# A change to a kernel

A Trainium2 kernel in Tile. Each change is traced through the code before it is run; then its result is given, and at the end why.

## The inputs

From the reference program:

~~~python
D_MODEL = 2048
BATCH = 1
SEQ = 256
DEPTH = 1
N_MIXERS = 3
HEAD_DIM = 64
N_HEADS = D_MODEL // HEAD_DIM
BRANCH = N_HEADS * HEAD_DIM
N_KV_A = N_HEADS // 8
KV_A = N_KV_A * HEAD_DIM
WINDOW = 128
BLOCK = 128
NORM_EPS = 1e-6
NEG = -1e30
A_COLS = BRANCH + 2 * KV_A + BRANCH
B_COLS = 4 * BRANCH
C_COLS = 4 * BRANCH + N_HEADS
HEAD_DIM_2 = 128
MOBA_HEADS = 8
MOBA_BLOCK = 256
MOBA_TOPK = 3
DSA_HEADS = 8
IDX_HEADS = 16
IDX_DIM = 64
DSA_TOPK_MAX = 256
D_FF = 4 * D_MODEL
ROPE_THETA = 10000.0
Q_CHUNK = 32
RMS_EPS = 1e-6
MOBA_W = MOBA_HEADS * HEAD_DIM_2
DSA_W = DSA_HEADS * HEAD_DIM_2
IN_SIZES = (3 * MOBA_W, 3 * DSA_W, IDX_HEADS * IDX_DIM, IDX_DIM, IDX_HEADS, D_MODEL, D_MODEL)
D_IN = 3 * MOBA_W + 3 * DSA_W + IDX_HEADS * IDX_DIM + IDX_DIM + IDX_HEADS + 2 * D_MODEL
_drawn_inputs = setup_inputs
def setup_inputs(seed=0):
    out = dict(first_inputs(seed))
    for name, value in second_inputs(seed + 1).items():
        if name != "x":
            out[name + "_2"] = value
    return out
def setup_inputs(seed=0):
    import zlib
    import numpy as np
    out = dict(_drawn_inputs(seed))
    spreads = {}
    factors = {'g_post': 2.715,
     'g_pre_mix_2': 2.948,
     'g_post_mix_2': 65.128,
     'g_pre_ffn_2': 69.134,
     'g_post_ffn_2': 120.921}
    for name, (base, spread) in spreads.items():
        noise = np.random.default_rng([zlib.crc32(name.encode()), seed]).standard_normal(out[name].shape)
        drawn = base * np.exp(spread * noise) if base else spread * noise
        out[name] = __import__('jax').numpy.asarray(drawn.astype(out[name].dtype))
    for name, factor in factors.items():
        out[name] = (out[name] * factor).astype(out[name].dtype)
    return out
~~~

## The kernel

This version passes the check below. Parts that the changes do not touch are left out, as marked.

~~~python
import contextlib
import math
import numpy as np
import concourse.bacc as bacc
import concourse.bass as bass
import concourse.tile as tile
from concourse import mybir
from concourse.bass_utils import run_bass_kernel_spmd
F32 = mybir.dt.float32
F32R = mybir.dt.float32r
AF = mybir.ActivationFunctionType
ALU = mybir.AluOpType
AX = mybir.AxisListType
PSUM = bass.MemoryType.PSUM
DRAM = bass.MemoryType.DRAM
T = 256
ADA_RATE = 0.32
GATE_RATE = 0.75
D = 2048
KT = D // 128
NEG = -1e30
SENT = -3e38
EPS = 1e-6
D_FF = 8192
FF_ROUND = 1024
N_ROUND = D_FF // FF_ROUND
SWA_SLOPES = [float(np.float32(2.0) ** np.float32(-8.0 * (i + 1) / 32)) for i in range(32)]
W2_UNITS = {"qi": [6144, 6656],
            "dsa": [(3072 + 512 * h, 4096 + 512 * h, 5120 + 512 * h) for h in range(2)],
            "moba": [(512 * h, 1024 + 512 * h, 2048 + 512 * h) for h in range(2)],
            "ga": [7248 + 512 * j for j in range(4)],
            "gb": [9296 + 512 * j for j in range(4)]}
def _build(nc, tc, I, OUT, top):
    def pool(es, name, bufs, **kw):
        return es.enter_context(tc.tile_pool(name=name, bufs=bufs, **kw))
    pc = pool(top, "pc", 1)
# ... lines 37 to 42 left out
    ptr = pool(top, "ptr", 3, space=PSUM)
    patt = pool(top, "patt", 1, space=PSUM)
    V, A, G, PE = nc.vector, nc.scalar, nc.gpsimd, nc.tensor
    def const(name, shape):
        t = pc.tile(shape, F32, name=name)
        nc.sync.dma_start(t, I[name])
        return t
    def bank(p, name):
        return p.tile([128, 512], F32, name=name)
    def half_tile(slot):
        return pht.tile([128, 2, 8, T], F32R, name=slot)
    def lhs(ht, hl, k, t):
        return ht[k // 8][:, hl, k % 8, t * 128:(t + 1) * 128]
    def split(src, shape, tag, pl):
        wh = pl.tile(shape, F32R, name="wh" + tag)
        wl = pl.tile(shape, F32R, name="wl" + tag)
        A.activation(wh, src, AF.Copy)
        V.tensor_tensor(wl, src, wh.bitcast(F32), op=ALU.subtract)
        return wh, wl
    def mm3(ps, ht, k, t, wh, wl, start, stop):
        PE.matmul(ps, lhs(ht, 0, k, t), wh, start=start, stop=False)
        PE.matmul(ps, lhs(ht, 0, k, t), wl, start=False, stop=False)
        PE.matmul(ps, lhs(ht, 1, k, t), wh, start=False, stop=stop)
    side, urgent = [], []
    def step(gens):
        while gens:
            try:
                next(gens[0])
                return
            except StopIteration:
                gens.pop(0)
    def drain(gens):
        while gens:
            step(gens)
    extra = []
    nsplit = [0]
    def split_pool():
        nsplit[0] += 1
        return extra[0] if extra and nsplit[0] % 9 >= 5 else psp
    def unit(w, u, ht, done, k0=0, nk=16, rate=0.0, lag=0, before=None, pace=0):
        ps = [bank(pacc, "acc") for _ in range(2)]
        parts = []
        due = 0.0
        nh = nk // 2
        def mms(t, n):
            wh, wl = parts[n]
            for kk in range(2):
                k = 2 * n + kk
                mm3(ps[t], ht, k0 + k, t, wh[:, kk], wl[:, kk], k == 0, k == nk - 1)
            if n == nh - 1:
                done(t, ps[t])
        for n in range(nh + lag):
            if n < nh:
                if n % 2 == 0:
                    if before:
                        before(n // 2)
                    rw = praw.tile([128, 4, 512], F32, name="rw")
                    src = w[u, n // 2].rearrange("p (k f) -> p k f", k=4)
                    if before and n == 0:
                        nc.sync.dma_start(rw[:, 0:2], src[:, 0:2])
                        nc.sync.dma_start(rw[:, 2:4], src[:, 2:4])
                    else:
                        nc.sync.dma_start(rw, src)
                parts.append(split(rw[:, 2 * (n % 2):2 * (n % 2) + 2], [128, 2, 512], "", split_pool()))
                mms(0, n)
            if n >= lag:
                mms(1, n - lag)
            for _ in range(pace):
                step(urgent)
            due += rate
            while due >= 1.0:
                step(side)
                due -= 1.0
    def evict_split(ht, k, t, src, n, scale=1.0):
        h = ht[k // 8]
        kk = k % 8
        oh = h[:, 0, kk:kk + n, t * 128:(t + 1) * 128]
        ol = h[:, 1, kk:kk + n, t * 128:(t + 1) * 128]
        A.activation(oh, src, AF.Copy, scale=scale)
        if scale == 1.0:
            V.tensor_tensor(ol, src, oh.bitcast(F32), op=ALU.subtract)
        else:
            V.scalar_tensor_tensor(ol, src, scale, oh.bitcast(F32), op0=ALU.mult, op1=ALU.subtract)
    def v3(ap, n=4):
        return ap.rearrange("p (k f) -> p k f", k=n)
    def to_operand(ht, k, t, nat, scale=1.0):
        tr = bank(ptr, "tr")
        for i in range(4):
            PE.transpose(tr[:, i * 128:(i + 1) * 128], nat[:, i * 128:(i + 1) * 128], ident)
        evict_split(ht, k, t, v3(tr), 4, scale)
    def rstd(ss, name):
        v = pst.tile([128, 1], F32, name=name + "v")
        r = pst.tile([128, 1], F32, name=name + "r")
        V.tensor_scalar(v, ss, 1.0 / D, EPS, op0=ALU.mult, op1=ALU.add)
        G.tensor_tensor(r, v, mhalf, op=ALU.pow)
        return r
    def scalar_of(src, c, name):
        o = pst.tile([128, 1], F32, name=name)
        V.tensor_scalar(o, src, c, None, op0=ALU.mult)
        return o
    mhalf = pc.tile([128, 1], F32, name="mhalf")
    V.memset(mhalf, -0.5)
    ones = pc.tile([128, 128], F32, name="ones")
    V.memset(ones, 1.0)
    gpre = const("gpre", [128, KT])
    P1 = contextlib.ExitStack()
    pada = pool(P1, "pada", 3)
    pa = pool(P1, "pa", 1)
    hA = [half_tile("A"), half_tile("B")]
    def load_xT(c):
        xr = pa.tile([128, 4, T], F32, name="xr", bufs=2)
        nc.sync.dma_start(xr, I["xT"][:, 4 * c:4 * c + 4])
        for i in range(4):
            k = 4 * c + i
            g = gpre[:, k:k + 1]
            oh = hA[k // 8][:, 0, k % 8]
            A.activation(oh, xr[:, i], AF.Copy, scale=g)
            V.scalar_tensor_tensor(hA[k // 8][:, 1, k % 8], xr[:, i], g, oh.bitcast(F32),
                                   op0=ALU.mult, op1=ALU.subtract)
    kv = [None, None]
    def keep(t, ps):
        kv[t] = ps
    unit(I["win1"], 0, hA, keep, before=load_xT)
    ident = const("ident", [128, 128])
    cT = const("cT", [128, KT])
    bT = const("bT", [128, 4, KT])
    gmixT = const("gmixT", [128, KT])
    gffnT = const("gffnT", [128, KT])
    distM = [const("dist0", [128, 128]), const("dist1", [128, 256])]
    causal = [const("caus0", [128, 128]), const("caus1", [128, 256])]
    sinkb = pc.tile([128, 32], F32, name="sinkb")
    nc.sync.dma_start(sinkb, I["sinks"][:].partition_broadcast(128))
    rope128 = const("rope128", [128, 2, 2, 64])
    rope64 = const("rope64", [128, 2, 2, 32])
    cs = pc.tile([128, KT], F32, name="cs")
    A.activation(cs, cT, AF.Tanh, scale=0.5)
    V.scalar_tensor_tensor(cs, cs, 1.0, cT, op0=ALU.add, op1=ALU.mult)
    V.tensor_scalar(cs, cs, 0.5, None, op0=ALU.mult)
    class AdaPool:
        def __init__(self, p):
            self.p = p
        def raw(self):
            return self.p.tile([128, 1024], F32, name="araw")
        def acc(self):
            return self.p.tile([128, 1024], F32, name="aacc", bufs=1)
        def row(self):
            return self.p.tile([128, 512], F32, name="arow", bufs=1)
    class AdaSlot:
        def __init__(self, slot):
            self.t = pht.tile([128, 4, 1024], F32, name=slot)
            self.n = 0
        def raw(self):
            self.n += 1
            return self.t[:, self.n % 3]
        def acc(self):
            return self.t[:, 3]
    ring = [AdaPool(pada)]
    def ada_sum(piece):
        acc = ring[0].acc()
        for k in range(KT):
            rw = ring[0].raw()
            nc.sync.dma_start(rw, I["wada"][piece, k])
            if k == 0:
                V.tensor_scalar(acc, rw, cs[:, k:k + 1], None, op0=ALU.mult)
            else:
                V.scalar_tensor_tensor(acc, rw, cs[:, k:k + 1], acc, op0=ALU.mult, op1=ALU.add)
            yield acc
    def ada_cols(first, p, out, which):
        for acc in ada_sum(first + p):
            yield
        ps = bank(ptr, "tr")
        for i in range(8):
            PE.matmul(ps[:, i:i + 1], acc[:, i * 128:(i + 1) * 128], ones[:, 0:1], start=True, stop=True)
        V.tensor_tensor(out[:, 8 * p:8 * p + 8], ps[:, 0:8], bT[:, which, 8 * p:8 * p + 8], op=ALU.add)
    def ada_rows(first, out, brow, grow):
        for p in range(2):
            for acc in ada_sum(first + p):
                yield
            for i in range(2):
                c0 = p * 1024 + i * 512
                br = ring[0].row()
                nc.sync.dma_start(br, brow[c0:c0 + 512].partition_broadcast(128))
                ps = bank(ptr, "tr")
                PE.matmul(ps, ones, acc[:, i * 512:(i + 1) * 512], start=True, stop=True)
                V.tensor_tensor(out[:, c0:c0 + 512], ps, br, op=ALU.add)
                gr = ring[0].row()
                nc.sync.dma_start(gr, grow[c0:c0 + 512].partition_broadcast(128))
                V.tensor_tensor(out[:, c0:c0 + 512], out[:, c0:c0 + 512], gr, op=ALU.mult)
    shT = [pc.tile([128, KT], F32, name=f"shT{i}") for i in range(2)]
    scT = [pc.tile([128, KT], F32, name=f"scT{i}") for i in range(2)]
    gains = [gmixT, gffnT]
    def ada_gain(i):
        V.scalar_tensor_tensor(scT[i], scT[i], 1.0, gains[i], op0=ALU.add, op1=ALU.mult)
        return
        yield
    side += [ada_cols(2, 0, scT[0], 1), ada_cols(2, 1, scT[0], 1), ada_gain(0), ada_cols(0, 0, shT[0], 0)]
    px = pool(P1, "px", 1)
    rr = []
    for t in range(2):
        ssx = pst.tile([128, 2], F32, name="ssx")
        for c in range(2):
            xs = px.tile([128, 1024], F32, name="xs")
            nc.sync.dma_start(xs, I["x"][t * 128:(t + 1) * 128, c * 1024:(c + 1) * 1024])
            A.activation(xs, xs, AF.Square, accum_out=ssx[:, c:c + 1])
        ss = pst.tile([128, 1], F32, name="ss")
        V.tensor_tensor(ss, ssx[:, 0:1], ssx[:, 1:2], op=ALU.add)
        r = rstd(ss, f"x{t}")
        rr.append((r, scalar_of(r, 0.125, f"xe{t}"), scalar_of(r, 0.5, f"xh{t}")))
    kTd = pa.tile([128, 4, T], F32, name="kTd")
    vn = pa.tile([128, 2, 256], F32, name="vn")
    for t in range(2):
        kn = pa.tile([128, 4, 2, 64], F32, name="kn")
# ... lines 255 to 257 left out
        tr = bank(ptr, "tr")
# ... lines 259 to 261 left out
    def swa_group(g, qTs, os):
        snk = sinkb[:, 8 * g:8 * g + 8]
        for t in range(2):
            nk = 128 * (t + 1)
            nb = t + 1
            mx = pst.tile([128, 8], F32, name="mx")
            den = pst.tile([128, 8], F32, name="den")
            es = pst.tile([128, 8], F32, name="es")
            po = bank(patt, "att")
            for hf in range(2):
                s = pa.tile([128, 4, 256], F32, name="s", bufs=2)
                sv = s[:, :, 0:nk]
                hs = slice(4 * hf, 4 * hf + 4)
                sps = [bank(ptr, "tr") for e in range(2)]
                for i in range(2):
                    for e in range(2):
                        PE.matmul(sps[e][:, i * nk:(i + 1) * nk], qTs[t][64 * e:64 * e + 64, 2 * hf + i],
                                  kTd[64 * e:64 * e + 64, g, 0:nk], start=True, stop=True)
                for i in range(2):
                    for e in range(2):
                        h = 2 * i + e
                        V.scalar_tensor_tensor(s[:, h, 0:nk], distM[t], -SWA_SLOPES[8 * g + 4 * hf + h],
                                               sps[e][:, i * nk:(i + 1) * nk], op0=ALU.mult, op1=ALU.add)
                yield
                V.tensor_reduce(mx[:, hs], sv, axis=AX.X, op=ALU.max)
                V.tensor_tensor(mx[:, hs], mx[:, hs], snk[:, hs], op=ALU.max)
                V.tensor_scalar(mx[:, hs], mx[:, hs], -1.0, None, op0=ALU.mult)
                for h in range(4):
                    hh = 4 * hf + h
                    A.activation(s[:, h, 0:nk], s[:, h, 0:nk], AF.Exp, bias=mx[:, hh:hh + 1],
                                 accum_out=den[:, hh:hh + 1])
                yield
                blocks = [(h, b) for h in range(4) for b in range(nb)]
                for b0 in range(0, len(blocks), 4):
                    tr = bank(ptr, "tr")
                    for i, (h, b) in enumerate(blocks[b0:b0 + 4]):
                        PE.transpose(tr[:, i * 128:(i + 1) * 128], s[:, h, b * 128:(b + 1) * 128], ident)
                    pT = pa.tile([128, 4, 128], F32, name="pT", bufs=2)
                    A.activation(pT, v3(tr), AF.Copy)
                    for i, (h, b) in enumerate(blocks[b0:b0 + 4]):
                        hh = 4 * hf + h
                        PE.matmul(po[:, hh * 64:(hh + 1) * 64], pT[:, i], vn[:, b, g * 64:(g + 1) * 64],
                                  start=b == 0, stop=b == nb - 1)
                    yield
            V.tensor_tensor(es, snk, mx, op=ALU.add)
            A.activation(es, es, AF.Exp)
            V.tensor_tensor(den, den, es, op=ALU.add)
            V.reciprocal(den, den)
            o = pa.tile([128, 512], F32, name="o", bufs=2)
            V.tensor_tensor(o.rearrange("p (h d) -> p h d", h=8), po.rearrange("p (h d) -> p h d", h=8),
                            den[:, :, None].to_broadcast([128, 8, 64]), op=ALU.mult)
            os.append(o)
            yield
    gA = [half_tile("C"), half_tile("D")]
    for g in range(4):
        qTs = [None, None]
        def q_done(t, ps):
            qn = pa.tile([128, 512], F32, name="qn", bufs=1)
            A.activation(qn, ps, AF.Copy, scale=rr[t][1])
            tr = bank(ptr, "tr")
            for p in range(4):
                PE.transpose(tr[:, p * 128:(p + 1) * 128], qn[:, p * 128:(p + 1) * 128], ident)
            qTs[t] = pa.tile([128, 4, 128], F32, name=f"qT{t}")
            A.activation(qTs[t], v3(tr), AF.Copy)
        unit(I["win1"], 1 + g, hA, q_done, rate=0.75)
        os = []
        urgent.append(swa_group(g, qTs, os))
        def z_done(t, ps):
            drain(urgent)
            tz = pa.tile([128, 512], F32, name="tz")
            A.activation(tz, ps, AF.Tanh, scale=rr[t][2])
            V.scalar_tensor_tensor(tz, tz, 1.0, os[t], op0=ALU.add, op1=ALU.mult)
            V.scalar_tensor_tensor(tz, ps, rr[t][2], tz, op0=ALU.mult, op1=ALU.mult)
            to_operand(gA, 4 * g, t, tz)
        unit(I["win1"], 5 + g, hA, z_done, rate=0.75, pace=2)
    drain(side)
    P1.close()
    def project_and_norm(es, w, ht, grow, xsrc, xdst, i, slots, first):
        with contextlib.ExitStack() as es:
            px = pool(es, "px", 1)
            yn = [px.tile([128, D], F32, name=f"yn{t}") for t in range(2)]
            ssy = [pst.tile([128, 4], F32, name=f"ssy{t}") for t in range(2)]
            out = [None, half_tile(slots[1])]
            if first:
                ring[0] = AdaSlot(slots[0])
                side.append(first)
            for j in range(4):
                if j == 3:
                    drain(side)
                    out[0] = half_tile(slots[0])
                    extra.append(spx)
                    nsplit[0] = -1
                def done(t, ps):
                    cc = slice(j * 512, (j + 1) * 512)
                    junk = pst.tile([128, 512], F32, name="junk", bufs=1)
                    A.activation(junk, ps, AF.Square, accum_out=ssy[t][:, j:j + 1])
                    if j == 3:
                        ss = pst.tile([128, 1], F32, name="ss")
                        V.tensor_reduce(ss, ssy[t], axis=AX.X, op=ALU.add)
                        r = rstd(ss, "y")
                    V.tensor_tensor(yn[t][:, cc], ps, grow[:, cc], op=ALU.mult)
                    if j == 3:
                        finish(t, r)
                def finish(t, r):
                    rows = slice(t * 128, (t + 1) * 128)
                    ss2 = pst.tile([128, 4], F32, name="ss2")
                    for c in range(4):
                        cc = slice(c * 512, (c + 1) * 512)
                        xp = px.tile([128, 512], F32, name="xp", bufs=4)
# ... lines 371 to 374 left out
                    ss = pst.tile([128, 1], F32, name="ss")
                    V.tensor_reduce(ss, ss2, axis=AX.X, op=ALU.add)
                    r = rstd(ss, "h")
                    dg = px.tile([128, 128], F32, name="diag")
                    A.activation(dg, ident, AF.Copy, scale=r)
                    for c in range(4):
# ... lines 381 to 383 left out
                        for k in range(4):
                            PE.matmul(tr[:, k * 128:(k + 1) * 128], xp[:, k * 128:(k + 1) * 128], dg,
                                      start=True, stop=True)
                        tmp = px.tile([128, 4, 128], F32, name="ntmp", bufs=1)
                        for k in range(4):
                            kk = 4 * c + k
                            src = tr[:, k * 128:(k + 1) * 128]
                            if k % 2:
                                V.tensor_scalar(tmp[:, k], src, scT[i][:, kk:kk + 1], shT[i][:, kk:kk + 1],
                                                op0=ALU.mult, op1=ALU.add)
                            else:
                                A.activation(tmp[:, k], src, AF.Identity, scale=scT[i][:, kk:kk + 1],
                                             bias=shT[i][:, kk:kk + 1])
                        evict_split(out, 4 * c, t, tmp, 4)
                xps = []
                unit(w, j, ht, done, lag=LAG if j == 3 else 0, rate=0.67 if first and j < 3 else 0.0)
        return out
    xsave = pdr.tile([T, D], F32, name="xsave")
    LAG = 7
    PX = contextlib.ExitStack()
    spx = pool(PX, "spx", 4, side="right")
    with contextlib.ExitStack() as P2:
        p2 = pool(P2, "p2", 1)
        grow = p2.tile([128, D], F32, name="gpost")
        nc.sync.dma_start(grow, I["gpost"][:].partition_broadcast(128))
        hT = project_and_norm(P2, I["wout1"], gA, grow, I["x"], xsave, 0, "AB", ada_cols(0, 1, shT[0], 0))
    def rope(pl, ps, t, tab, nh, half):
        c = tab[:, t, 0][:, None, :]
        sn = tab[:, t, 1][:, None, :]
        fa = pl.tile([128, 512], F32, name="ra", bufs=1)
        fb = pl.tile([128, 512], F32, name="rb", bufs=1)
        n = nh * 2 * half
        a = fa[:, 0:n].rearrange("p (h e d) -> p h e d", h=nh, e=2)
        b = fb[:, 0:n].rearrange("p (h e d) -> p h e d", h=nh, e=2)
        src = ps.rearrange("p (h e d) -> p h e d", h=nh, e=2)
        sh = [128, nh, half]
        for e in range(2):
            V.tensor_tensor(a[:, :, e], src[:, :, e], c.to_broadcast(sh), op=ALU.mult)
            V.tensor_tensor(b[:, :, e], src[:, :, 1 - e], sn.to_broadcast(sh), op=ALU.mult)
        V.tensor_tensor(a[:, :, 0], a[:, :, 0], b[:, :, 0], op=ALU.subtract)
        V.tensor_tensor(a[:, :, 1], a[:, :, 1], b[:, :, 1], op=ALU.add)
        return fa[:, 0:n]
    def transposed(out, nat):
        tr = bank(ptr, "tr")
        for p in range(4):
            PE.transpose(tr[:, p * 128:(p + 1) * 128], nat[:, p * 128:(p + 1) * 128], ident)
        A.activation(out, v3(tr), AF.Copy)
    def index_unit(j, lag):
        def done(t, ps):
            transposed(qiT[:, 4 * j:4 * j + 4, t * 128:(t + 1) * 128], rope(prp, ps, t, rope64, 8, 32))
        unit(I["win2"], j, hT, done, lag=lag)
    qiT = pht.tile([128, 8, T], F32, name="C")
    with contextlib.ExitStack() as PR:
# ... lines 437 to 441 left out
    PA = contextlib.ExitStack()
    ptz = pool(PA, "ptz", 2, side="right")
    ring[0] = AdaPool(pool(PA, "pada3", 3, side="right"))
    side += [ada_cols(8, 0, scT[1], 3), ada_cols(8, 1, scT[1], 3)]
    with contextlib.ExitStack() as P3a:
        prp = pool(P3a, "prp3", 1)
        pi = prp
        index_unit(1, 0)
        rw = praw.tile([128, KT, 80], F32, name="rw")
        nc.sync.dma_start(rw, I["wki"])
        ps = bank(pacc, "acc")
        for g in range(2):
            wkh, wkl = split(rw[:, 8 * g:8 * g + 8], [128, 8, 80], "", psp)
            for kk in range(8):
                k = 8 * g + kk
                xh, xl = (hT[g][:, e, kk] for e in range(2))
                PE.matmul(ps[0:80, 0:T], wkh[:, kk], xh, start=k == 0, stop=False)
                PE.matmul(ps[0:80, 0:T], wkh[:, kk], xl, start=False, stop=False)
                PE.matmul(ps[0:80, 0:T], wkl[:, kk], xh, start=False, stop=k == KT - 1)
        kw = pi.tile([80, T], F32, name="kw")
        A.activation(kw, ps[0:80, 0:T], AF.Copy)
        kiT = pi.tile([128, T], F32, name="kiT")
        wi = []
        for t in range(2):
# ... lines 466 to 468 left out
            kid = pi.tile([128, 2, 64], F32, name="kid")
            V.tensor_copy(kid, nat[:, None, :].to_broadcast([128, 2, 64]))
            w = pi.tile([128, 16], F32, name=f"wi{t}")
# ... lines 472 to 476 left out
        def index_mask(t):
            nk = 128 * (t + 1)
            hpb = 512 // nk
            sc = pi.tile([128, nk], F32, name=f"sc{t}")
            m = pi.tile([128, nk], F32, name=f"dm{t}")
            dmask.append(m)
            for b in range(8 // hpb):
# ... lines 484 to 489 left out
                for e in range(2):
                    rl = pi.tile([128, 512], F32, name="rl", bufs=2)
# ... lines 492 to 501 left out
            for i in range(8):
                m8 = pst.tile([128, 8], F32, name="m8")
# ... lines 504 to 511 left out
        SC = 128.0 ** -0.5
        pb = pool(P3a, "pb", 1)
        oT = [None, half_tile("D")]
        def attend(mask, qT, kT, vv, kt0):
            for t in range(2):
                nk = 128 * (t + 1)
                hpb = 512 // nk
                s = pb.tile([128, 4, 256], F32, name="s", bufs=2)
                sv = s[:, :, 0:nk]
                mx = pst.tile([128, 4], F32, name="mx4")
                den = pst.tile([128, 4], F32, name="den4")
# ... lines 523 to 544 left out
                for b0 in range(0, len(blocks), 4):
# ... lines 546 to 548 left out
                    pT = pb.tile([128, 4, 128], F32, name="pT", bufs=2)
# ... lines 550 to 557 left out
        def qkv(mask, us, kt0, rate):
            got = {}
            def done(n):
                def f(t, ps):
                    if t == 0:
                        if n == "q" and attending:
                            drain(urgent)
                        shape = [128, 2, 512] if n == "v" else [128, 4, T]
                        got[n] = pb.tile(shape, F32, name=n + "T", bufs=1 + (n == "k"))
                    if n == "v":
                        A.activation(got[n][:, t], ps, AF.Copy)
                    else:
                        transposed(got[n][:, :, t * 128:(t + 1) * 128], rope(prp, ps, t, rope128, 4, 64))
                return f
# ... lines 572 to 579 left out
        for hf in range(2):
            qkv(causal, [8 + 3 * hf + i for i in range(3)], 4 * hf, ADA_RATE)
        drain(side)
        def gate(u, rate, pace=0):
            th = [None, None]
            def done(t, ps):
                th[t] = ptz.tile([128, 512], F32, name=f"th{t}")
                A.activation(th[t], ps, AF.Tanh, scale=0.5)
            unit(I["win2"], u, hT, done, rate=rate, pace=pace)
            return th
        th = gate(14, 0.0, 2)
        drain(urgent)
    pgg = pool(P3, "pgg", 1)
    with contextlib.ExitStack() as P3b:
        pm = pool(P3b, "pm", 1)
        mix = [pm.tile([128, D], F32, name=f"mix{t}") for t in range(2)]
        gg1 = pgg.tile([128, D], F32, name="gg1")
        side.append(ada_rows(4, gg1, I["bgt1"], I["gpmix"]))
        side += [ada_cols(6, 0, shT[1], 2), ada_cols(6, 1, shT[1], 2), ada_gain(1)]
        for j in range(4):
            if j:
                th = gate(14 + j, GATE_RATE)
            unit(I["wmo"], j, oT,
                 lambda t, ps: V.scalar_tensor_tensor(mix[t][:, j * 512:(j + 1) * 512], th[t], 1.0, ps,
                                                      op0=ALU.add, op1=ALU.mult), 0, 8, rate=GATE_RATE)
        mT = [half_tile("C"), None]
        def dsa_out(j, th):
            def done(t, ps):
                m = mix[t][:, j * 512:(j + 1) * 512]
                V.scalar_tensor_tensor(th[t], th[t], 1.0, ps, op0=ALU.add, op1=ALU.mult)
                V.tensor_tensor(m, m, th[t], op=ALU.add)
                to_operand(mT, 4 * j, t, m, 0.5)
            unit(I["wdo"], j, oT, done, 8, 8, rate=GATE_RATE)
        for j in range(2):
            dsa_out(j, gate(18 + j, GATE_RATE))
        ths = [gate(20, GATE_RATE), gate(21, GATE_RATE)]
        mT[1] = half_tile("A")
        for j in range(2, 4):
            dsa_out(j, ths[j - 2])
        drain(side)
    PA.close()
    xsave2 = pdr.tile([T, D], F32, name="xsave2")
    PX = contextlib.ExitStack()
    spx = pool(PX, "spx4", 4, side="right")
    hF = project_and_norm(P3, I["wo"], mT, gg1, xsave, xsave2, 1, "BD", None)
    def ff1_unit(fT, r, j, lag, rate):
        def done(t, ps):
            rl = pft.tile([128, 512], F32, name="rl")
            A.activation(rl, ps, AF.Relu)
            V.scalar_tensor_tensor(rl, ps, 0.0, rl, op0=ALU.max, op1=ALU.mult)
            to_operand(fT, 4 * j, t, rl)
        unit(I["wf1"], 2 * r + j, hF, done, rate=rate, lag=lag)
    fT0 = [half_tile("A")]
    with contextlib.ExitStack() as PF:
# ... lines 634 to 638 left out
    with contextlib.ExitStack() as P5:
        pf = pool(P5, "pf", 1)
        pft = pool(P5, "pft", 2)
        ring[0] = AdaPool(pool(P5, "pada5", 3))
        gg2 = pf.tile([128, D], F32, name="gg2")
        side.append(ada_rows(10, gg2, I["bgt2"], I["gpffn"]))
        facc = [pf.tile([128, D], F32, name=f"facc{t}") for t in range(2)]
        xn = [pf.tile([128, D], F32, name=f"xf{t}") for t in range(2)]
        ssf = [pst.tile([128, 4], F32, name=f"ssf{t}") for t in range(2)]
        def ff1(r):
            fT = [half_tile("AC"[r % 2])] if r else fT0
            for j in range(r == 0, 2):
                ff1_unit(fT, r, j, 0, 0.5)
            return fT
        def ff2(r, fT):
            for j in range(4):
                def done(t, ps):
                    o = facc[t][:, j * 512:(j + 1) * 512]
                    if r == 0:
                        V.tensor_copy(o, ps)
                    else:
                        V.tensor_tensor(o, ps, o, op=ALU.add)
                    if r < N_ROUND - 1:
                        return
                    junk = pst.tile([128, 512], F32, name="junk", bufs=1)
                    A.activation(junk, o, AF.Square, accum_out=ssf[t][:, j:j + 1])
                    if j == 3:
                        ss = pst.tile([128, 1], F32, name="ss")
                        V.tensor_reduce(ss, ssf[t], axis=AX.X, op=ALU.add)
                        rs = rstd(ss, "y")
                    V.tensor_tensor(o, o, gg2[:, j * 512:(j + 1) * 512], op=ALU.mult)
                    if j == 3:
                        output(t, rs)
                unit(I["wf2"], 4 * r + j, fT, done, 0, 8, rate=0.5, lag=3 if r == N_ROUND - 1 and j == 3 else 0)
        def output(t, r):
            for c in range(4):
                cc = slice(c * 512, (c + 1) * 512)
                V.scalar_tensor_tensor(xn[t][:, cc], facc[t][:, cc], r, xn[t][:, cc], op0=ALU.mult, op1=ALU.add)
                nc.sync.dma_start(OUT[t * 128:(t + 1) * 128, cc], xn[t][:, cc])
# ... lines 678 to 685 left out
        ff2(N_ROUND - 1, prev)
def _tiles(w, cols):
    k = w.shape[0]
    out = np.empty((len(cols), k // 512, 128, 2048), np.float32)
    for u, c in enumerate(cols):
        out[u] = w[:, c:c + 512].reshape(k // 512, 4, 128, 512).transpose(0, 2, 1, 3).reshape(k // 512, 128, 2048)
    return out
def _columns(v, n=KT):
    return np.ascontiguousarray(v.reshape(n, 128).T)
def _layout(x, g_pre, g_post, w_in_a, w_out_a, sinks_a, c_2, w_ada_2, b_ada_2, g_pre_mix_2, g_post_mix_2,
            w_in_2, w_moba_out_2, w_dsa_out_2, w_o_2, g_pre_ffn_2, g_post_ffn_2, w_ff1_2, w_ff2_2):
    f = np.float32
    every = list(range(0, D, 512))
    a = {}
    xs = np.asarray(x)[0]
    a["x"] = np.ascontiguousarray(xs)
    a["xT"] = np.ascontiguousarray(xs.T.reshape(KT, 128, T).transpose(1, 0, 2))
    a["gpre"] = _columns(g_pre[0])
    a["gpost"] = g_post[0]
    a["win1"] = _tiles(w_in_a[0], [2048] + every + [2560 + c for c in every])
    a["wout1"] = _tiles(w_out_a[0], every)
    a["sinks"] = sinks_a[0]
    a["cT"] = _columns(c_2[0])
    wada = w_ada_2[0].reshape(KT, 128, 12, 1024)
    a["wada"] = np.ascontiguousarray(wada.transpose(2, 0, 1, 3))
    b = b_ada_2[0].reshape(6, D)
    a["bT"] = np.ascontiguousarray(np.stack([_columns(b[i]) for i in (0, 1, 3, 4)], axis=1))
    a["bgt1"] = b[2]
    a["bgt2"] = b[5]
    a["gmixT"] = _columns(g_pre_mix_2[0])
    a["gffnT"] = _columns(g_pre_ffn_2[0])
    a["gpmix"] = g_post_mix_2[0]
    a["gpffn"] = g_post_ffn_2[0]
    w2 = w_in_2[0]
    cols = list(W2_UNITS["qi"])
    for n in ("dsa", "moba"):
        for u in W2_UNITS[n]:
            cols += list(u)
    cols += W2_UNITS["ga"] + W2_UNITS["gb"]
    a["win2"] = _tiles(w2, cols)
    a["wki"] = np.ascontiguousarray(w2[:, 7168:7248].reshape(KT, 128, 80).transpose(1, 0, 2))
    a["wmo"] = _tiles(w_moba_out_2[0], every)
    a["wdo"] = _tiles(w_dsa_out_2[0], every)
    a["wo"] = _tiles(w_o_2[0], every)
    a["wf1"] = _tiles(w_ff1_2[0], list(range(0, D_FF, 512)))
    w = w_ff2_2[0]
    a["wf2"] = np.concatenate([_tiles(w[r * FF_ROUND:(r + 1) * FF_ROUND], every) for r in range(N_ROUND)])
    a["ident"] = np.eye(128, dtype=f)
    qi = np.arange(128)[:, None]
    kj = np.arange(256)[None, :]
    d1 = (qi + 128 - kj).astype(f)
    bad = f(1e33)
    d1 = np.where((d1 >= 0) & (d1 < 128), d1, bad)
    a["dist1"] = d1.astype(f)
    a["dist0"] = np.ascontiguousarray(d1[:, 128:]).astype(f)
    a["caus0"] = np.where(kj[:, :128] <= qi, 0.0, NEG).astype(f)
    a["caus1"] = np.where(kj <= qi + 128, 0.0, NEG).astype(f)
    for dim in (128, 64):
        half = dim // 2
        inv = np.power(f(10000.0), -np.arange(half, dtype=f) / f(half)).astype(f)
        ang = np.arange(T, dtype=f)[:, None] * inv[None, :]
        tab = np.stack([np.cos(ang), np.sin(ang)], axis=1).astype(f)
        a[f"rope{dim}"] = np.ascontiguousarray(tab.reshape(2, 128, 2, half).transpose(1, 0, 2, 3))
    return {n: np.ascontiguousarray(v) for n, v in a.items()}
_USED = ["x", "g_pre", "g_post", "w_in_a", "w_out_a", "sinks_a", "c_2", "w_ada_2", "b_ada_2", "g_pre_mix_2",
         "g_post_mix_2", "w_in_2", "w_moba_out_2", "w_dsa_out_2", "w_o_2", "g_pre_ffn_2", "g_post_ffn_2",
         "w_ff1_2", "w_ff2_2"]
def kernel(**inputs):
    a = _layout(**{n: np.asarray(inputs[n]) for n in _USED})
    nc = bacc.Bacc("TRN2", target_bir_lowering=False, num_devices=1)
    arrays, I = {}, {}
    for n, v in a.items():
        arrays["in_" + n] = v
        I[n] = nc.dram_tensor("in_" + n, v.shape, mybir.dt.from_np(v.dtype), kind="ExternalInput").ap()
    out = nc.dram_tensor("out_0", (T, D), F32, kind="ExternalOutput").ap()
# ... lines 761 to 766 left out
~~~

## The check

Each version is built for the chip and then run in the instruction-level simulator with its race detector on. The run must end, and the outputs must be finite and agree with the reference within bounds. A version can fail by a data race, a semaphore race, a deadlock, NaN or inf, wrong values, a read of memory that it has not written, or a refusal by the build. The simulator fills memory that was never written with NaN and refuses most reads of bytes that still belong to an earlier tile. Tile gives a tile its slot at its first write; tiles of one tag take their slots in the order in which the code first writes them, while other ready work may be reordered; a deadlock over slots is found when the kernel is built.

## Change 1, to the kernel above

~~~diff
--- before.py
+++ after.py
@@ -14,6 +14,7 @@
 PSUM = bass.MemoryType.PSUM
 DRAM = bass.MemoryType.DRAM
 T = 256
+ADA1_RATE = 0.86
 ADA_RATE = 0.32
 GATE_RATE = 0.75
 D = 2048
@@ -63,7 +64,7 @@
         PE.matmul(ps, lhs(ht, 0, k, t), wh, start=start, stop=False)
         PE.matmul(ps, lhs(ht, 0, k, t), wl, start=False, stop=False)
         PE.matmul(ps, lhs(ht, 1, k, t), wh, start=False, stop=stop)
-    side, urgent = [], []
+    side, urgent, later = [], [], []
     def step(gens):
         while gens:
             try:
@@ -71,6 +72,9 @@
                 return
             except StopIteration:
                 gens.pop(0)
+    def flush():
+        while later:
+            later.pop(0)()
     def drain(gens):
         while gens:
             step(gens)
@@ -92,21 +96,24 @@
             if n == nh - 1:
                 done(t, ps[t])
         for n in range(nh + lag):
+            due_now, later[:] = later[:], []
             if n < nh:
+                use = before(n) if before else None
                 if n % 2 == 0:
-                    if before:
-                        before(n // 2)
                     rw = praw.tile([128, 4, 512], F32, name="rw")
                     src = w[u, n // 2].rearrange("p (k f) -> p k f", k=4)
-                    if before and n == 0:
-                        nc.sync.dma_start(rw[:, 0:2], src[:, 0:2])
-                        nc.sync.dma_start(rw[:, 2:4], src[:, 2:4])
-                    else:
+                    if not before:
                         nc.sync.dma_start(rw, src)
-                parts.append(split(rw[:, 2 * (n % 2):2 * (n % 2) + 2], [128, 2, 512], "", split_pool()))
+                hh = slice(2 * (n % 2), 2 * (n % 2) + 2)
+                if before:
+                    nc.sync.dma_start(rw[:, hh], src[:, hh])
+                    use()
+                parts.append(split(rw[:, hh], [128, 2, 512], "", split_pool()))
                 mms(0, n)
             if n >= lag:
                 mms(1, n - lag)
+            for f in due_now:
+                f()
             for _ in range(pace):
                 step(urgent)
             due += rate
@@ -144,36 +151,42 @@
     V.memset(mhalf, -0.5)
     ones = pc.tile([128, 128], F32, name="ones")
     V.memset(ones, 1.0)
+    warm = pc.tile([128, 1], F32, name="warm")
+    A.activation(warm, ones[:, 0:1], AF.Tanh)
     gpre = const("gpre", [128, KT])
     P1 = contextlib.ExitStack()
     pada = pool(P1, "pada", 3)
     pa = pool(P1, "pa", 1)
     hA = [half_tile("A"), half_tile("B")]
-    def load_xT(c):
-        xr = pa.tile([128, 4, T], F32, name="xr", bufs=2)
-        nc.sync.dma_start(xr, I["xT"][:, 4 * c:4 * c + 4])
-        for i in range(4):
-            k = 4 * c + i
-            g = gpre[:, k:k + 1]
-            oh = hA[k // 8][:, 0, k % 8]
-            A.activation(oh, xr[:, i], AF.Copy, scale=g)
-            V.scalar_tensor_tensor(hA[k // 8][:, 1, k % 8], xr[:, i], g, oh.bitcast(F32),
-                                   op0=ALU.mult, op1=ALU.subtract)
+    def load_xT(n):
+        xr = pa.tile([128, 2, T], F32, name="xr", bufs=4)
+        nc.sync.dma_start(xr, I["xT"][:, 2 * n:2 * n + 2])
+        def use():
+            for i in range(2):
+                k = 2 * n + i
+                g = gpre[:, k:k + 1]
+                oh = hA[k // 8][:, 0, k % 8]
+                A.activation(oh, xr[:, i], AF.Copy, scale=g)
+                V.scalar_tensor_tensor(hA[k // 8][:, 1, k % 8], xr[:, i], g, oh.bitcast(F32),
+                                       op0=ALU.mult, op1=ALU.subtract)
+        return use
     kv = [None, None]
     def keep(t, ps):
         kv[t] = ps
     unit(I["win1"], 0, hA, keep, before=load_xT)
-    ident = const("ident", [128, 128])
-    cT = const("cT", [128, KT])
-    bT = const("bT", [128, 4, KT])
-    gmixT = const("gmixT", [128, KT])
-    gffnT = const("gffnT", [128, KT])
-    distM = [const("dist0", [128, 128]), const("dist1", [128, 256])]
-    causal = [const("caus0", [128, 128]), const("caus1", [128, 256])]
+    first = const("first", [128, 624])
+    second = pc.tile([128, 768], F32, name="second")
+    ident = first[:, 0:128]
+    distM = [first[:, 128:256], first[:, 256:512]]
+    cT = first[:, 512:528]
+    bT = first[:, 528:592].rearrange("p (i k) -> p i k", i=4)
+    gmixT = first[:, 592:608]
+    gffnT = first[:, 608:624]
+    causal = [second[:, 0:128], second[:, 128:384]]
+    rope128 = second[:, 384:640].rearrange("p (t e d) -> p t e d", t=2, e=2)
+    rope64 = second[:, 640:768].rearrange("p (t e d) -> p t e d", t=2, e=2)
     sinkb = pc.tile([128, 32], F32, name="sinkb")
     nc.sync.dma_start(sinkb, I["sinks"][:].partition_broadcast(128))
-    rope128 = const("rope128", [128, 2, 2, 64])
-    rope64 = const("rope64", [128, 2, 2, 32])
     cs = pc.tile([128, KT], F32, name="cs")
     A.activation(cs, cT, AF.Tanh, scale=0.5)
     V.scalar_tensor_tensor(cs, cs, 1.0, cT, op0=ALU.add, op1=ALU.mult)
@@ -207,13 +220,27 @@
             else:
                 V.scalar_tensor_tensor(acc, rw, cs[:, k:k + 1], acc, op0=ALU.mult, op1=ALU.add)
             yield acc
-    def ada_cols(first, p, out, which):
-        for acc in ada_sum(first + p):
+    cols = [pc.tile([128, 2, 2 * KT], F32, name=f"cols{i}") for i in range(2)]
+    scT = [pc.tile([128, KT], F32, name=f"scT{i}") for i in range(2)]
+    shT = [c[:, 0, KT:] for c in cols]
+    gains = [gmixT, gffnT]
+    def ada_cols(i, half, first, last):
+        cb, th = ring[0].acc(), ring[0].raw()
+        nc.sync.dma_start(cb, I["crow"][half * 1024:(half + 1) * 1024].partition_broadcast(128))
+        A.activation(th, cb, AF.Tanh, scale=0.5)
+        V.scalar_tensor_tensor(cb, th, 1.0, cb, op0=ALU.add, op1=ALU.mult)
+        for b in range(first, last):
+            rw = ring[0].raw()
+            nc.sync.dma_start(rw, I["wadaT"][i, half, b])
+            V.scalar_tensor_tensor(rw, rw, 0.5, cb, op0=ALU.mult, op1=ALU.mult, accum_out=cols[i][:, half, b:b + 1])
             yield
-        ps = bank(ptr, "tr")
-        for i in range(8):
-            PE.matmul(ps[:, i:i + 1], acc[:, i * 128:(i + 1) * 128], ones[:, 0:1], start=True, stop=True)
-        V.tensor_tensor(out[:, 8 * p:8 * p + 8], ps[:, 0:8], bT[:, which, 8 * p:8 * p + 8], op=ALU.add)
+    def ada_mod(i):
+        c = cols[i][:, 0]
+        V.tensor_tensor(c, c, cols[i][:, 1], op=ALU.add)
+        V.tensor_tensor(c, c, bT[:, 2 * i:2 * i + 2].rearrange("p i k -> p (i k)"), op=ALU.add)
+        V.scalar_tensor_tensor(scT[i], c[:, 0:KT], 1.0, gains[i], op0=ALU.add, op1=ALU.mult)
+        return
+        yield
     def ada_rows(first, out, brow, grow):
         for p in range(2):
             for acc in ada_sum(first + p):
@@ -228,14 +255,7 @@
                 gr = ring[0].row()
                 nc.sync.dma_start(gr, grow[c0:c0 + 512].partition_broadcast(128))
                 V.tensor_tensor(out[:, c0:c0 + 512], out[:, c0:c0 + 512], gr, op=ALU.mult)
-    shT = [pc.tile([128, KT], F32, name=f"shT{i}") for i in range(2)]
-    scT = [pc.tile([128, KT], F32, name=f"scT{i}") for i in range(2)]
-    gains = [gmixT, gffnT]
-    def ada_gain(i):
-        V.scalar_tensor_tensor(scT[i], scT[i], 1.0, gains[i], op0=ALU.add, op1=ALU.mult)
-        return
-        yield
-    side += [ada_cols(2, 0, scT[0], 1), ada_cols(2, 1, scT[0], 1), ada_gain(0), ada_cols(0, 0, shT[0], 0)]
+    side += [ada_cols(0, 0, 0, 32), ada_cols(0, 1, 0, 16)]
     px = pool(P1, "px", 1)
     rr = []
     for t in range(2):
@@ -323,17 +343,17 @@
                 PE.transpose(tr[:, p * 128:(p + 1) * 128], qn[:, p * 128:(p + 1) * 128], ident)
             qTs[t] = pa.tile([128, 4, 128], F32, name=f"qT{t}")
             A.activation(qTs[t], v3(tr), AF.Copy)
-        unit(I["win1"], 1 + g, hA, q_done, rate=0.75)
+        unit(I["win1"], 1 + g, hA, q_done, rate=ADA1_RATE if g else 0.0)
         os = []
         urgent.append(swa_group(g, qTs, os))
         def z_done(t, ps):
             drain(urgent)
-            tz = pa.tile([128, 512], F32, name="tz")
+            tz = pa.tile([128, 512], F32, name="tz", bufs=2)
             A.activation(tz, ps, AF.Tanh, scale=rr[t][2])
             V.scalar_tensor_tensor(tz, tz, 1.0, os[t], op0=ALU.add, op1=ALU.mult)
             V.scalar_tensor_tensor(tz, ps, rr[t][2], tz, op0=ALU.mult, op1=ALU.mult)
-            to_operand(gA, 4 * g, t, tz)
-        unit(I["win1"], 5 + g, hA, z_done, rate=0.75, pace=2)
+            later.append(lambda: to_operand(gA, 4 * g, t, tz))
+        unit(I["win1"], 5 + g, hA, z_done, rate=ADA1_RATE, pace=2)
     drain(side)
     P1.close()
     def project_and_norm(es, w, ht, grow, xsrc, xdst, i, slots, first):
@@ -344,7 +364,7 @@
             out = [None, half_tile(slots[1])]
             if first:
                 ring[0] = AdaSlot(slots[0])
-                side.append(first)
+                side.extend(first)
             for j in range(4):
                 if j == 3:
                     drain(side)
@@ -398,6 +418,7 @@
                 xps = []
                 unit(w, j, ht, done, lag=LAG if j == 3 else 0, rate=0.67 if first and j < 3 else 0.0)
         return out
+    nc.sync.dma_start(second, I["second"])
     xsave = pdr.tile([T, D], F32, name="xsave")
     LAG = 7
     PX = contextlib.ExitStack()
@@ -406,7 +427,7 @@
         p2 = pool(P2, "p2", 1)
         grow = p2.tile([128, D], F32, name="gpost")
         nc.sync.dma_start(grow, I["gpost"][:].partition_broadcast(128))
-        hT = project_and_norm(P2, I["wout1"], gA, grow, I["x"], xsave, 0, "AB", ada_cols(0, 1, shT[0], 0))
+        hT = project_and_norm(P2, I["wout1"], gA, grow, I["x"], xsave, 0, "AB", [ada_cols(0, 1, 16, 32), ada_mod(0)])
     def rope(pl, ps, t, tab, nh, half):
         c = tab[:, t, 0][:, None, :]
         sn = tab[:, t, 1][:, None, :]
@@ -442,7 +463,7 @@
     PA = contextlib.ExitStack()
     ptz = pool(PA, "ptz", 2, side="right")
     ring[0] = AdaPool(pool(PA, "pada3", 3, side="right"))
-    side += [ada_cols(8, 0, scT[1], 3), ada_cols(8, 1, scT[1], 3)]
+    side.append(ada_cols(1, 0, 0, 32))
     with contextlib.ExitStack() as P3a:
         prp = pool(P3a, "prp3", 1)
         pi = prp
@@ -594,8 +615,7 @@
         pm = pool(P3b, "pm", 1)
         mix = [pm.tile([128, D], F32, name=f"mix{t}") for t in range(2)]
         gg1 = pgg.tile([128, D], F32, name="gg1")
-        side.append(ada_rows(4, gg1, I["bgt1"], I["gpmix"]))
-        side += [ada_cols(6, 0, shT[1], 2), ada_cols(6, 1, shT[1], 2), ada_gain(1)]
+        side += [ada_rows(0, gg1, I["bgt1"], I["gpmix"]), ada_cols(1, 1, 0, 32), ada_mod(1)]
         for j in range(4):
             if j:
                 th = gate(14 + j, GATE_RATE)
@@ -608,7 +628,7 @@
                 m = mix[t][:, j * 512:(j + 1) * 512]
                 V.scalar_tensor_tensor(th[t], th[t], 1.0, ps, op0=ALU.add, op1=ALU.mult)
                 V.tensor_tensor(m, m, th[t], op=ALU.add)
-                to_operand(mT, 4 * j, t, m, 0.5)
+                later.append(lambda: to_operand(mT, 4 * j, t, m, 0.5))
             unit(I["wdo"], j, oT, done, 8, 8, rate=GATE_RATE)
         for j in range(2):
             dsa_out(j, gate(18 + j, GATE_RATE))
@@ -627,7 +647,7 @@
             rl = pft.tile([128, 512], F32, name="rl")
             A.activation(rl, ps, AF.Relu)
             V.scalar_tensor_tensor(rl, ps, 0.0, rl, op0=ALU.max, op1=ALU.mult)
-            to_operand(fT, 4 * j, t, rl)
+            later.append(lambda: to_operand(fT, 4 * j, t, rl))
         unit(I["wf1"], 2 * r + j, hF, done, rate=rate, lag=lag)
     fT0 = [half_tile("A")]
     with contextlib.ExitStack() as PF:
@@ -641,7 +661,7 @@
         pft = pool(P5, "pft", 2)
         ring[0] = AdaPool(pool(P5, "pada5", 3))
         gg2 = pf.tile([128, D], F32, name="gg2")
-        side.append(ada_rows(10, gg2, I["bgt2"], I["gpffn"]))
+        side.append(ada_rows(2, gg2, I["bgt2"], I["gpffn"]))
         facc = [pf.tile([128, D], F32, name=f"facc{t}") for t in range(2)]
         xn = [pf.tile([128, D], F32, name=f"xf{t}") for t in range(2)]
         ssf = [pst.tile([128, 4], F32, name=f"ssf{t}") for t in range(2)]
@@ -705,15 +725,15 @@
     a["win1"] = _tiles(w_in_a[0], [2048] + every + [2560 + c for c in every])
     a["wout1"] = _tiles(w_out_a[0], every)
     a["sinks"] = sinks_a[0]
-    a["cT"] = _columns(c_2[0])
-    wada = w_ada_2[0].reshape(KT, 128, 12, 1024)
-    a["wada"] = np.ascontiguousarray(wada.transpose(2, 0, 1, 3))
+    wada = w_ada_2[0].reshape(D, 6, D)
+    a["wada"] = np.stack([wada[:, i].reshape(KT, 128, 2, 1024)[:, :, p] for i in (2, 5) for p in range(2)])
+    a["wadaT"] = np.stack([np.concatenate([wada[:, i].T.reshape(KT, 128, 2, 1024).transpose(2, 0, 1, 3)
+                                           for i in pair], axis=1) for pair in ((1, 0), (4, 3))])
+    a["crow"] = c_2[0]
     b = b_ada_2[0].reshape(6, D)
-    a["bT"] = np.ascontiguousarray(np.stack([_columns(b[i]) for i in (0, 1, 3, 4)], axis=1))
+    bT = [_columns(b[i]) for i in (1, 0, 4, 3)]
     a["bgt1"] = b[2]
     a["bgt2"] = b[5]
-    a["gmixT"] = _columns(g_pre_mix_2[0])
-    a["gffnT"] = _columns(g_pre_ffn_2[0])
     a["gpmix"] = g_post_mix_2[0]
     a["gpffn"] = g_post_ffn_2[0]
     w2 = w_in_2[0]
@@ -730,22 +750,22 @@
     a["wf1"] = _tiles(w_ff1_2[0], list(range(0, D_FF, 512)))
     w = w_ff2_2[0]
     a["wf2"] = np.concatenate([_tiles(w[r * FF_ROUND:(r + 1) * FF_ROUND], every) for r in range(N_ROUND)])
-    a["ident"] = np.eye(128, dtype=f)
     qi = np.arange(128)[:, None]
     kj = np.arange(256)[None, :]
     d1 = (qi + 128 - kj).astype(f)
     bad = f(1e33)
     d1 = np.where((d1 >= 0) & (d1 < 128), d1, bad)
-    a["dist1"] = d1.astype(f)
-    a["dist0"] = np.ascontiguousarray(d1[:, 128:]).astype(f)
-    a["caus0"] = np.where(kj[:, :128] <= qi, 0.0, NEG).astype(f)
-    a["caus1"] = np.where(kj <= qi + 128, 0.0, NEG).astype(f)
+    d1 = d1.astype(f)
+    a["first"] = np.concatenate([np.eye(128, dtype=f), d1[:, 128:], d1, _columns(c_2[0])] + bT +
+                                [_columns(g_pre_mix_2[0]), _columns(g_pre_ffn_2[0])], axis=1)
+    second = [np.where(kj[:, :128] <= qi, 0.0, NEG).astype(f), np.where(kj <= qi + 128, 0.0, NEG).astype(f)]
     for dim in (128, 64):
         half = dim // 2
         inv = np.power(f(10000.0), -np.arange(half, dtype=f) / f(half)).astype(f)
         ang = np.arange(T, dtype=f)[:, None] * inv[None, :]
         tab = np.stack([np.cos(ang), np.sin(ang)], axis=1).astype(f)
-        a[f"rope{dim}"] = np.ascontiguousarray(tab.reshape(2, 128, 2, half).transpose(1, 0, 2, 3))
+        second.append(tab.reshape(2, 128, 2, half).transpose(1, 0, 2, 3).reshape(128, 4 * half))
+    a["second"] = np.concatenate(second, axis=1)
     return {n: np.ascontiguousarray(v) for n, v in a.items()}
 _USED = ["x", "g_pre", "g_post", "w_in_a", "w_out_a", "sinks_a", "c_2", "w_ada_2", "b_ada_2", "g_pre_mix_2",
          "g_post_mix_2", "w_in_2", "w_moba_out_2", "w_dsa_out_2", "w_o_2", "g_pre_ffn_2", "g_post_ffn_2",
~~~

### Trace

1. The diff, hunk by hunk.
   - `ADA1_RATE = 0.86`: a step rate for `side`.
   - `later` and `flush`: a list of deferred closures, and a helper that empties it.
   - `unit`: `due_now, later[:] = later[:], []` at the start of each trip, `f()` after the matmuls. The raw DMA is halved when `before` is given.
   - `warm`, `load_xT`: a [128,1] tile. `xr` becomes [128,2,256] with 4 slots, loaded per n and consumed by `use()`.
   - `first`, `second`: packed constants of 624 and 768 columns.
   - `ada_cols`, `ada_mod`: columns now come from VectorE row products with `accum_out` into `cols[i]`.
   - SWA loop: new rates, `tz` with 2 slots, `to_operand(gA, ...)` deferred.
   - `project_and_norm`: `side.extend(first)`, then a DMA of `second`.
   - P3: new `side` lists. `dsa_out` and `ff1_unit` defer `to_operand`.
   - `_layout`: `wada` cut to 4 pieces; new `wadaT`, `crow`, `first`, `second`.

2. `load_xT` and the halved loads. At n=0, `xr` takes `xT[:, 0:2]`, `rw[:, 0:2]` is loaded, and `use()` writes k=0,1. The matmuls of n=0 read k=0,1. At n=1, `rw[:, 2:4]` and k=2,3 follow; at n=7, k=14,15. `use` is called in the trip that made it, so its `n` and `xr` belong to that call. Every operand is written before its read.

3. Packed constants. `first` has 128+128+256+16+64+16+16 = 624 columns. The host concatenates identity, `d1[:, 128:]`, `d1`, the column form of c, four 16-column pieces, and two gains, in that order. `second` has 128+256+256+128 = 768, and the host order is caus0, caus1, rope128, rope64. Its first printed read is the rope of the index units, after `nc.sync.dma_start(second, I["second"])`. Both sizes and both orders agree.

4. `ada_cols`. Does the new sum equal the old product? `cb` becomes c(1+tanh(c/2)), and each chunk computes 0.5·w·cb with its sum along the free dimension into `cols[i][:, half, b:b+1]`. For i=0 the pair is (1,0), so b 0–15 is scale and b 16–31 is shift; `bT` is ordered (1,0,4,3). `ada_mod` adds the halves and the bias, and `shT[i]` is the columns from 16 on. Half 0 runs 0–32; half 1 runs 0–16 in P1 and 16–32 in the projection. All 64 entries for i=0 are written before `ada_mod(0)`. `ada_mod(0)` is drained at j=3, before `finish`.
   The operands are SBUF fp32 starting at partition 0, so the Trainium skill's quadrant rule for two SBUF inputs is not touched. This closes.

5. `ada_rows(0, ...)` and `ada_rows(2, ...)`: `wada` is stacked as (2,p0), (2,p1), (5,p0), (5,p1). `first + p` gives 0,1 and 2,3. `ada_sum` still reads `cs`, which is still built from `cT`. This closes.

6. Which trip runs a deferred closure? In a lag-0 unit with nh=8, `done` is called at n=7, from `mms(0, 7)` and then `mms(1, 7)`. `due_now` was copied at the start of that trip, so both closures stay in `later`. They run in trip n=0 of the next `unit`, after its `mms(0, 0)` and `mms(1, 0)`. No printed line calls `flush`.

7. Which values do the closures see? In `dsa_out`, `j` is a parameter and `m`, `t` are locals of `done`; each call has its own. In `ff1_unit`, `fT` and `j` are parameters and `rl`, `t` are locals. Both bind correctly. In `z_done`, `t` and `tz` are locals, but `g` in `lambda: to_operand(gA, 4 * g, t, tz)` is the variable of `for g in range(4)` in `_build`. It is read when the lambda runs.

8. Running the loop by hand:
   - g=0: `unit(I["win1"], 5, ...)` ends with two closures pending. The loop sets g=1 and calls `unit(I["win1"], 2, ...)`. In its trip 0 the closures evaluate `4 * g` = 4 and write head group 0 into k=4..7.
   - g=1: its closures run with g=2 and write k=8..11.
   - g=2: its closures run with g=3 and write k=12..15.
   - g=3: the loop ends with g=3. Its closures run in the first `wout1` unit and write k=12..15 again.
   Is `g` rebound in between? `swa_group` has its own parameter `g`, `use` has its own local, and `for g in range(2)` in P3a comes later. So 3 stays.
   The result is that k=0..3 of `gA` is written by nothing. `evict_split` is the only writer of `gA`, through `to_operand`, and it writes `h[:, 0, kk:kk + n, ...]` and the low half with kk = 4 (k=4) in `gA[0]`.

9. Who reads k=0..3? `project_and_norm(P2, I["wout1"], gA, ...)` calls `unit(w, 0, gA, ...)`. Its trip 0 issues `mm3` with k=0 and k=1, whose stationary operand is `ht[0][:, hl, k, ...]`; trip 1 reads k=2,3. `gA[0]` is the slot "C" tile, and its first use in the printed lines is `gA = [half_tile("C"), half_tile("D")]`. Columns kk 0..3 were never written there. The simulator holds NaN in such bytes, so both `acc` banks turn NaN from the first matmul.
   `A.activation(junk, ps, AF.Square, accum_out=...)` and `yn` then carry NaN into `rstd`. The host layout cannot repair this, as `gA` is on-chip only.

10. A second place: the closures of g=3 read `tz` after `P1.close()` has ended pool `pa`, and the closures of `dsa_out(3, ...)` read `mix` after `P3b` ends. The Trainium skill does not say what the builder does with a tile used after its pool closes. It might refuse the use, or it might count these as accessors that delay the release. This is possible, not shown.

11. Slots of `tz`: two closures hold both slots until the next unit's trip 0, and the next `z_done` comes a whole unit later. No wait closes on itself.

12. Parts of `project_and_norm` and `finish` are left out, but the lines that pass `gA` to `unit` are printed.

13. Weighing. The late-bound `g` is certain on every schedule: `gA` k=0..3 has no writer, and the first `wout1` matmul reads it. Those bytes hold NaN, so the likely first report is NaN on the way; a direct report of an unwritten read, or a refusal over the closed pool, is the alternative. The forecast is failure by NaN.

Verdict before the run: it produces NaN or inf (chance of passing: 3 in 100).

### Result

The version read memory that it had not written, or went out of bounds.

~~~text
RuntimeError: Attempt to read data for sbuf tensor C_357 (id: 68) accessed memory that's uninitialized
~~~

## Trying a fix

Steps 7 to 9: `C_357` (id 68) is likely `gA[0]`, the slot "C" tile whose k=0..3 stay unwritten. Binding `4 * g` when the closure is made cures it. `flush` before pools close mends step 10's places and, likely, the `PF` block.

~~~diff
--- before.py
+++ after.py
@@ -353,7 +353,8 @@
             V.scalar_tensor_tensor(tz, tz, 1.0, os[t], op0=ALU.add, op1=ALU.mult)
             V.scalar_tensor_tensor(tz, ps, rr[t][2], tz, op0=ALU.mult, op1=ALU.mult)
-            later.append(lambda: to_operand(gA, 4 * g, t, tz))
+            later.append(lambda k=4 * g: to_operand(gA, k, t, tz))
         unit(I["win1"], 5 + g, hA, z_done, rate=ADA1_RATE, pace=2)
     drain(side)
+    flush()
     P1.close()
     def project_and_norm(es, w, ht, grow, xsrc, xdst, i, slots, first):
@@ -638,4 +639,5 @@
             dsa_out(j, ths[j - 2])
         drain(side)
+        flush()
     PA.close()
     xsave2 = pdr.tile([T, D], F32, name="xsave2")
@@ -650,4 +652,6 @@
             later.append(lambda: to_operand(fT, 4 * j, t, rl))
         unit(I["wf1"], 2 * r + j, hF, done, rate=rate, lag=lag)
+        if r == 0 and j == 0:
+            flush()
     fT0 = [half_tile("A")]
     with contextlib.ExitStack() as PF:
~~~

Each head group now writes its own four columns of `gA`, so k=0..15 are all written before the `wout1` matmuls read them. The flushes emit the last closures while `tz`, `mix` and likely `rl` still have open pools, and they add no tile. The left-out feed-forward lines remain a risk, as does a value error in the new column sums, which the first fault would have hidden. Passing is likely. Chance of passing: 87 in 100.

The patched version passed the check.

The run bears out that binding `4 * g` early cures the unwritten read, since by the code no flush writes k=0..3 of `gA`; the patched version was not run on a chip. "mends step 10's places" is not proven: no run showed a fault there or tested a flush alone, and the `PF` one guesses at left-out lines. The flushes give up the delay past the next unit's first matmuls for the last closures. No other printed closure shows this slip.

## Why change 1 failed

The rule is Python's: a lambda reads a free variable when it runs, not when it is made. Before the change `z_done` called `to_operand` directly, while `g` was still its own group's.

A chip would be harmed (not run): by the code, whatever bytes k=0..3 hold would enter the product, groups 0 and 1 would sit at the wrong rows, and group 3 would overwrite group 2.

The trace in hindsight. The cause was found, but the form of the failure was missed. Steps 6 to 8 decided it, and they hold.

Step 9 is false at "both `acc` banks turn NaN from the first matmul": the simulator stopped at the read, so no NaN was reported. Its next sentence, that the `AF.Square` activation and `yn` "carry NaN into `rstd`", falls with it. Step 13's "the likely first report is NaN on the way" falls too; the unwritten read that it kept as an alternative is what occurred.

Step 10's "It might refuse the use" did not come about: the failing version was built with both uses and reached the simulator. The patched version flushes before those pools close.

To carry over. When a change defers work into a closure that runs after the loop has moved on, list each free variable of the closure and its value at the time of the call. Then check that the deferred writes still cover every index that the next reader takes.
